# A change to a kernel

A Trainium2 kernel in raw Bass. Each change is traced through the code before it is run; then its result is given, and at the end why.

## The inputs

From the reference program:

~~~python
D_MODEL = 1024
BATCH = 1
SEQ = 1024
DEPTH = 2
SC_GROUPS = 8
SC_GROUP_DIM = 64
SC_WIDTH = SC_GROUPS * SC_GROUP_DIM
CONV_WIDTH = 3
ATT_HEADS = 8
HEAD_DIM = 64
IDX_HEADS = 4
IDX_DIM = 64
TOPK_MAX = 256
Q_BLOCK = 128
ROT_DIM = HEAD_DIM // 4
ROPE_THETA = 500000.0
IDX_SCALE = (IDX_HEADS * IDX_DIM) ** -0.5
ATT_SCALE = HEAD_DIM ** -0.5
SG_GROUPS = 8
SG_GROUP_DIM = 64
SG_WIDTH = SG_GROUPS * SG_GROUP_DIM
SG_CHUNK = 128
GLA_HEADS = 4
GLA_DK = 64
GLA_DV = 128
GLA_RANK = 16
GLA_CHUNK = 64
GATE_NORMALIZER = 16.0
D_FF = 2816
EPS = 1e-6
LN_EPS = 1e-5
N_EVEN = (DEPTH + 1) // 2
N_ODD = DEPTH // 2
EVEN_SIZES = (3 * SC_WIDTH, ATT_HEADS * HEAD_DIM, HEAD_DIM, HEAD_DIM, IDX_HEADS * IDX_DIM, IDX_DIM, IDX_HEADS)
EVEN_COLS = int(sum(EVEN_SIZES))
EVEN_SPLIT = tuple(int(c) for c in np.cumsum(EVEN_SIZES)[:-1])
EVEN_MIX = SC_WIDTH + ATT_HEADS * HEAD_DIM
ODD_COLS = int(sum(ODD_SIZES))
ODD_SPLIT = tuple(int(c) for c in np.cumsum(ODD_SIZES)[:-1])
def setup_inputs(seed: int = 0) -> dict:
    key = jax.random.key(seed)
    ks = iter(jax.random.split(key, 32))
    def nrm(shape, scale):
        return jax.random.normal(next(ks), shape, jnp.float32) * scale
    def gain(shape):
        return 1.0 + nrm(shape, 0.1)
    x = nrm((BATCH, SEQ, D_MODEL), 1.0)
    offsets = jax.random.randint(next(ks), (BATCH, 1), 0, 1024, dtype=jnp.int32)
    positions = jnp.arange(SEQ, dtype=jnp.int32)[None, :] + offsets
    return {
        'x': x,
        'positions': positions,
        'ev_norm': gain((N_EVEN, D_MODEL)),
        'ev_w_in': nrm((N_EVEN, D_MODEL, EVEN_COLS), D_MODEL ** -0.5),
        'sc_conv_w': nrm((N_EVEN, CONV_WIDTH, SC_WIDTH), CONV_WIDTH ** -0.5),
        'q_norm': gain((N_EVEN, HEAD_DIM)),
        'k_norm': gain((N_EVEN, HEAD_DIM)),
        'ev_w_out': nrm((N_EVEN, EVEN_MIX, D_MODEL), EVEN_MIX ** -0.5),
        'od_norm': gain((N_ODD, D_MODEL)),
        'od_w_in': nrm((N_ODD, D_MODEL, ODD_COLS), D_MODEL ** -0.5),
        'sg_ln_g': gain((N_ODD, SG_WIDTH)),
        'sg_ln_b': nrm((N_ODD, SG_WIDTH), 0.1),
        'sg_w': nrm((N_ODD, SG_GROUPS, SG_CHUNK, SG_CHUNK), SG_CHUNK ** -0.5),
        'sg_b': gain((N_ODD, SG_GROUPS, SG_CHUNK)),
        'gla_w_gate': nrm((N_ODD, GLA_RANK, GLA_HEADS * GLA_DK), GLA_RANK ** -0.5),
        'gla_b_gate': nrm((N_ODD, GLA_HEADS * GLA_DK), 0.1),
        'gla_o_norm': gain((N_ODD, GLA_DV)),
        'od_w_out': nrm((N_ODD, ODD_MIX, D_MODEL), ODD_MIX ** -0.5),
        'ffn_norm': gain((DEPTH, D_MODEL)),
        'ffn_w_up': nrm((DEPTH, D_MODEL, 2 * D_FF), D_MODEL ** -0.5),
        'ffn_conv_w': nrm((DEPTH, CONV_WIDTH, 2 * D_FF), CONV_WIDTH ** -0.5),
        'ffn_conv_b': nrm((DEPTH, 2 * D_FF), 0.01),
        'ffn_w_down': nrm((DEPTH, D_FF, D_MODEL), D_FF ** -0.5),
    }
def setup_inputs(seed=0):
    import zlib
    import numpy as np
    out = dict(_drawn_inputs(seed))
    spreads = {}
    factors = {'q_norm': 5.163, 'k_norm': 4.957, 'gla_b_gate': 4.522, 'ffn_conv_b': 6.054}
    for name, (base, spread) in spreads.items():
        noise = np.random.default_rng([zlib.crc32(name.encode()), seed]).standard_normal(out[name].shape)
        drawn = base * np.exp(spread * noise) if base else spread * noise
        out[name] = __import__('jax').numpy.asarray(drawn.astype(out[name].dtype))
    for name, factor in factors.items():
        out[name] = (out[name] * factor).astype(out[name].dtype)
    return out
~~~

## The kernel

This version passes the check below. Parts that the changes do not touch are left out, as marked.

~~~python
from contextlib import ExitStack
import concourse.bass as bass
from concourse import mybir
F32 = mybir.dt.float32
F16 = mybir.dt.float16
I32 = mybir.dt.int32
U8 = mybir.dt.uint8
ALU = mybir.AluOpType
ACT = mybir.ActivationFunctionType
AX_X = mybir.AxisListType.X
P = 128
D = 1024
T = 1024
KT = D // P
NB = T // P
HALF = 512
W_SCALE = 256.0
W_UNSCALE = 1.0 / W_SCALE
# ... lines 19 to 21 left out
HEADS, HD = 8, 64
# ... lines 23 to 40 left out
FT = D_FF // P
# ... lines 42 to 45 left out
BY_DVE = [4, 3]
ACT_GROUPS = [7, 2], [6, 5]
BY_ACT = ACT_GROUPS[1] + ACT_GROUPS[0]
SEARCH = BY_DVE + BY_ACT
# ... lines 50 to 52 left out
VECTOR_MIX_BITS = [at + MIX_EVERY * i for at in (MIX_PROD, MIX_NEAR_TAP, MIX_FAR_TAP, MIX_SECOND, MIX_LOW) for i in range(4)]
SHARED = 2
LOW_AT_BIT = {2: 1, 3: 4, 4: 6, 5: 9, 6: 12, 7: 14, 8: 17, 9: 20, 10: 22, 11: 25}
SEARCH_BEGIN_STEPS = 12
SHARED_BY_DVE = [bit for bit in range(SEARCH_BITS) if bit not in VECTOR_MIX_BITS]
# ... lines 58 to 63 stand in the diff
VEC_AT = {}
_n = 0
for _k, _v in VEC_ROWS.items():
    VEC_AT[_k] = _n
    _n += _v
NVEC = _n
POOL_NORMS = (1, 3)
def build(nc, t, out):
    ctx = ExitStack()
    with ctx:
# ... lines 74 to 80 left out
        xT = sb("xT", [P, KT, T])
# ... lines 82 to 85 left out
        work = sb("work", [P, 4, T])
# ... lines 87 to 97 left out
        arena_all = sb("arena", [P, A_FRONT + A_WORDS])
        arena = arena_all[:, A_FRONT:]
        def view(at, shape, dt=F32):
# ... lines 101 to 110 left out
            elif len(shape) == 3:
# ... lines 112 to 147 left out
        score = [view(8736 + score_at[b], [P * (b + 1)]) for b in range(NB)]
# ... lines 149 to 160 left out
        (S_V, S_CAND, S_COUNT, S_NEG, S_TAKE, S_NEGI, S_NEAR, S_TRY, S_BACK) = range(9)
        srch = sb("srch", [P, 9, 8])
        srch_i = srch[:].bitcast(I32)
# ... lines 164 to 166 left out
        for _c, _b in enumerate(SEARCH):
            _at = sum(P * (x + 1) for x in SEARCH[:_c])
# ... lines 169 to 173 left out
        last_signs = [sign_row[:, _at:_at + P * (SEARCH[0] + 1)], att[:, 1, 256:512].bitcast(F16)] + signs
# ... lines 175 to 235 left out
        w_parts, w_split, unit_done = sem("w_parts"), sem("w_split"), sem("unit_done")
# ... lines 237 to 239 left out
        tok_rms, tok_rstd, tok_normed = rms_ready, rstd_ready, rstd_spread
        hf_ready, hhi_ready, h_ready, h_ready_pool = sem("hf_ready"), sem("hhi_ready"), sem("h_ready"), sem("h_ready_pool")
        tm_done, tm_copied, tm_step, rms9_ready = sem("tm_done"), sem("tm_copied"), sem("tm_step"), sem("rms9_ready")
        tm_roped, tm_high, tm_low = sem("tm_roped"), sem("tm_high"), sem("tm_low")
        tm_turned, tm_evict_act, tm_evict_dve = sem("tm_turned"), sem("tm_evict_act"), sem("tm_evict_dve")
# ... lines 245 to 250 stand in the diff
        top_step, mask_ready = sem("top_step"), sem("mask_ready")
        cand_ready, act_counted = sem("cand_ready"), sem("act_counted")
        s_done, masked_max, exp_done = sem("s_done"), sem("masked_max"), sem("exp_done")
        p_turned, p_hi, p_lo = sem("p_turned"), sem("p_hi"), sem("p_lo")
        pv_done, o_ready = sem("pv_done"), sem("o_ready")
# ... lines 256 to 294 left out
        unit0, ring0 = {}, {}
        nu = nr = 0
        order = [("ev_tm", 8, 0), ("ev_sc", 12, 12), ("ev_out_a", 8, 8), ("ev_out", 8, 10), ("up0", 2, 2), ("plain0", 0, 4),
# ... lines 298 to 301 left out
        for name, count, ring in order:
            unit0[name], ring0[name] = nu, nr
# ... lines 304 to 308 left out
        def woven(kind, i):
            return unit0["down0c_and_tm"] + WOVEN.index((kind, i))
# ... lines 311 to 322 left out
        for _g, (_f0, _nf) in enumerate(GROUPS):
# ... lines 324 to 333 left out
        def group_of(f):
            return max(g for g, (f0, _) in enumerate(GROUPS) if f >= f0)
# ... lines 336 to 444 left out
        def early_pair(m):
            return pair(m % 3 if m < EARLY_ALONE else 0)
# ... lines 447 to 467 left out
        def _(sp):
# ... lines 469 to 510 left out
            def ffn_stream(layer):
# ... lines 512 to 521 left out
                sp.wait_ge(unit_done, ring0[("ev_out", "od_out")[layer]] + 1)
# ... lines 523 to 525 left out
                sp.wait_ge(w_split, unit0[f"up{layer}"] + 2)
# ... lines 527 to 574 left out
        def _(pool):
# ... lines 576 to 588 left out
            G = nc.gpsimd
# ... lines 590 to 626 left out
            def split(n, slot, src, scaled, hi, lo, ring=None, hi_by_act=False, low_at=None):
# ... lines 628 to 630 left out
                if ring is not None:
                    pool.wait_ge(unit_done, ring - 1)
# ... lines 633 to 640 left out
            def split_ring(n, u, words, ring, low_at=None):
                s = u % 2
                split(n, s, stage[:, s, 0:words], w_scaled[:, 0:words], w_hi[:, s, 0:words], w_lo[:, s, 0:words], ring, low_at=low_at)
# ... lines 644 to 671 left out
            def su_first(layer, p):
# ... lines 673 to 677 left out
                if p == 0:
                    pool.wait_ge(w_split, unit0[f"up{layer}"] + 2)
# ... lines 680 to 682 left out
                G.tensor_tensor(sums_a[:, 0, :], up[:, 0, :], up[:, 1, :], ALU.add).then_inc(su_sum, 1)
# ... lines 684 to 720 left out
            def split_woven(down_words):
                for n, (kind, i) in enumerate(WOVEN, unit0["down0c_and_tm"]):
# ... lines 723 to 739 left out
                    else:
# ... lines 741 to 743 left out
                        ring = None if late else ring0["down0c"] + (i if kind == "down" else 6 + i)
                        split(n, s, stage[:, s, 0:words], w_scaled[:, 0:words], hi, lo, ring)
            def ffn_split(layer):
# ... lines 747 to 772 left out
                for m in range(KT):
                    split_ring(unit0["down1c"] + m, m, nf * P, ring0["down1c"] + m)
            for i, k in enumerate(TW_BY_POOL):
# ... lines 776 to 795 left out
                nc.gpsimd.tensor_scalar(mix_hi[:, i, :], work[:, 1, :], 1.0, 1.0, ALU.mult, ALU.mult).then_inc(a_hi, 1)
            for u in range(12):
                split_ring(unit0["ev_sc"] + u, u, 1024, ring0["ev_sc"] + u if u >= 2 else None, LOW_AT_BIT.get(u))
                if u >= 3 and u % 3 == 0:
                    mixer_tap(u // 3 - 1)
                if u >= 3 and u % 3 == 1:
# ... lines 802 to 810 stand in the diff
                pool.wait_ge(ranked, b - 1)
                nc.gpsimd.tensor_scalar(s, s, value, -PENALTY, ALU.is_le, ALU.mult).then_inc(pick_step, 1)
                pool.wait_ge(pick_step, 2 * (b - 2) + 1)
                nc.gpsimd.tensor_tensor(s, s, capped[:, 0:L], ALU.add).then_inc(pick_step, 1)
                pool.wait_ge(pick_step, 2 * (b - 2) + 2)
                nc.gpsimd.tensor_tensor(s[:, 1:L], s[:, 1:L], capped[:, 0:L - 1], ALU.subtract).then_inc(picked, 1)
            split_section("ev_out", 2, 3, words=lambda u: (KT - EARLY_KS) * P)
            split_tail("ev_out", 6, (KT - EARLY_KS) * P)
# ... lines 819 to 824 left out
            pool.wait_ge(w_split, unit0["od_r_b"] + 2)
# ... lines 826 to 833 left out
            for j in range(6):
                n, s = unit0["od_out_a"] + j, j % 2
# ... lines 836 to 838 left out
                if j == 2:
# ... lines 840 to 843 left out
                    pool.wait_ge(unit_done, ring0["od_out_a"])
# ... lines 845 to 852 left out
        def _(pe):
# ... lines 854 to 913 left out
            def first_two_units(n):
                for hf in range(2):
                    for k in range(KT):
                        wait_tile(n, hf, k)
                        for slot in range(2):
# ... lines 919 to 923 left out
                            if hf == 1 and k == KT - 1:
                                last.then_inc(unit_done, 1)
# ... lines 926 to 942 left out
            def tail_units(base, nk, weights, hi, lo, k0, pairs, split_at, between):
                for hf in range(2):
                    for mi in range(2):
# ... lines 946 to 948 left out
                        for k in range(nk):
# ... lines 950 to 953 left out
                            if k == nk - 1:
                                last.then_inc(unit_done, 1)
# ... lines 956 to 968 left out
            def ffn(layer):
                c0 = 2 * FT * layer + 4
                pe.wait_ge(conv_done, c0)
                pe.wait_ge(w_split, unit0[f"up{layer}"] + 2)
# ... lines 973 to 982 left out
                def plain(p):
                    q, s = su_of(layer, p), bank_set(tile_of(p))
                    hi, lo = set_hi[q % 2][4], set_lo[q % 2][4]
                    for g in range(2):
# ... lines 987 to 1000 left out
                        last.then_inc(unit_done, 1)
                plain(FIRST)
                plain(SECOND)
                def down():
# ... lines 1005 to 1007 left out
                    def part(m, k0, k1):
# ... lines 1009 to 1016 left out
                        if k1 == nf:
                            last.then_inc(unit_done, 1)
# ... lines 1019 to 1023 left out
                    pe.wait_ge(w_split, unit0["down0c_and_tm"] + 1 if step == 2 else ready)
                    part(0, 0, nf - 1)
                    pe.wait_ge(w_split, unit0["down0c_and_tm"] + 2 if step == 2 else ready + 1)
# ... lines 1027 to 1029 left out
                    with pe.Fori(0, 2) as i:
                        for mi in range(2):
                            pe.wait_ge(x_added, i * 2 + (at + 3 + mi))
                            pe.wait_ge(w_split, i * (2 * step) + (ready + (2 + mi) * step))
                            three_pass(mi, nf, hid_hi, hid_lo, 0, pair(p0 + mi), True, True).then_inc(unit_done, 1)
# ... lines 1035 to 1094 left out
            def odd():
# ... lines 1096 to 1121 left out
                for u in range(2):
                    pe.wait_ge(otm_copied, NB - 1 + u)
                    pe.wait_ge(w_split, unit0["od_r_b"] + u + 1)
                    three_pass(u, 8, h_hi, h_lo, 0, pair(u), True, True).then_inc(unit_done, 1)
# ... lines 1126 to 1134 left out
                def project_u(i):
# ... lines 1136 to 1139 left out
                    pe.wait_ge(w_split, unit0["od_u"] + i + 1)
                    three_pass(i % 2, 8, h_hi, h_lo, 0, pair(i % 2), True, True).then_inc(unit_done, 1)
# ... lines 1142 to 1182 left out
                def project_kq(i):
# ... lines 1184 to 1190 left out
                    pe.wait_ge(w_split, unit0["od_kq"] + i + 1)
# ... lines 1192 to 1199 left out
                    last.then_inc(unit_done, 1)
# ... lines 1201 to 1214 left out
                def half_unit(piece):
                    j, part = divmod(piece, 2)
                    dst = pair(1 + 2 * (j % 2))
                    if part == 0:
# ... lines 1219 to 1223 left out
                        pe.wait_ge(w_split, unit0["od_out_a"] + j + 1)
# ... lines 1225 to 1230 left out
                    if part == 1:
                        last.then_inc(unit_done, 1)
# ... lines 1233 to 1269 left out
                def out_part(m, k0, k1):
# ... lines 1271 to 1279 left out
                    if k1 == KT:
                        last.then_inc(unit_done, 1)
# ... lines 1282 to 1289 left out
                pe.wait_ge(w_split, unit0["od_out"] + 1)
# ... lines 1291 to 1295 left out
                pe.wait_ge(w_split, unit0["od_out"] + 2)
# ... lines 1297 to 1300 left out
                with pe.Fori(0, 2) as i:
                    for mi in range(2):
                        pe.wait_ge(x_added, i * 2 + (2 + OD_AT + 1 + mi))
                        pe.wait_ge(w_split, i * 2 + (unit0["od_out"] + 3 + mi))
                        three_pass(mi, 4, mix_hi, mix_lo, 4, pair(HEAD_PAIR[mi]), True, True).then_inc(unit_done, 1)
                tail_units(OD_AT, 4, (tail_hi, tail_lo), mix_hi, mix_lo, 4, HEAD_PAIR,
                           [unit0["od_out_b"] + 5 + mi for mi in range(2)],
# ... lines 1308 to 1397 left out
            for n in range(12):
                pe.wait_ge((a_cg, a_prod, a_f)[n % 3], 1)
                if n >= 4:
                    i0, g0 = divmod(n - 4, 3)
                    pe.wait_ge((a_cg, a_prod, a_f)[g0], i0 + (2, 2, 3)[g0])
                pe.wait_ge(w_split, unit0["ev_sc"] + n + 1)
# ... lines 1404 to 1411 stand in the diff
                    for hf in range(2):
                        last = mm(early_pair(m)[:, hf * HALF:(hf + 1) * HALF], w, a[:, k, hf * HALF:(hf + 1) * HALF],
                                  start=(k == 0 and pss == 0), stop=(k == EARLY_KS - 1 and pss == 2))
                if k == EARLY_KS - 1:
                    last.then_inc(unit_done, 1)
            def early_unit(m):
                if m == 0:
                    pe.wait_ge(a_f, 5)
                elif m == 1:
                    pe.wait_ge(a_cg, 5)
                elif m == 2:
                    pe.wait_ge(a_prod, 5)
                else:
                    pe.wait_ge(early_added, EARLY0 + m - 2)
                pe.wait_ge(w_split, unit0["ev_out_a"] + m + 1)
                three_pass(m % 2, EARLY_KS, mix_hi, mix_lo, 0, early_pair(m), True, True).then_inc(unit_done, 1)
            def scores(n):
                b, h = divmod(n, HEADS)
                L = P * (b + 1)
# ... lines 1431 to 1437 stand in the diff
                        last = mm(dst[:, c:min(L, c + HALF)], q_st[:, h, b * P:(b + 1) * P],
# ... lines 1439 to 1444 stand in the diff
                    pe.wait_ge(exp_done, HEADS * b + h + 1)
                for tile in head_tiles[b, h]:
                    _, _, bank, s0, s1 = tiles[tile]
                    if tile >= 3:
                        pe.wait_ge(p_lo, tile - 2)
# ... lines 1450 to 1453 left out
            def weigh(n):
# ... lines 1455 to 1458 left out
                for s in range(b + 1):
                    for pss, (p_, v_) in enumerate(((pT_hi, v_hi), (pT_hi, v_lo), (pT_lo, v_hi))):
                        last = mm(ps[:, 6, h * HD:(h + 1) * HD], p_[:, h % 2, s * P:(s + 1) * P], v_[:, s, :],
                                  start=(s == 0 and pss == 0), stop=(s == b and pss == 2))
                last.then_inc(pv_done, 1)
            for m in range(EARLY_ALONE):
                early_unit(m)
# ... lines 1466 to 1472 stand in the diff
                b, h = divmod(n, HEADS)
                if n in EARLY_PIECES:
                    early_piece(*EARLY_PIECES[n])
                if n + 2 < HEADS * NB:
                    scores(n + 2)
# ... lines 1478 to 1486 left out
            with pe.Fori(0, 3) as i:
                for mi in range(2):
                    pe.wait_ge(x_added, i * 2 + (EV_AT + 1 + mi))
                    pe.wait_ge(w_split, i * 2 + (unit0["ev_out"] + 1 + mi))
                    three_pass(mi, KT - EARLY_KS, mix_hi, mix_lo, EARLY_KS, pair(mi), True, True,
                               {4: (p_lo, len(tiles))} if mi == 0 else {}).then_inc(unit_done, 1)
            tail_units(EV_AT, KT - EARLY_KS, (tail_hi, tail_lo), mix_hi, mix_lo, EARLY_KS, (0, 1),
                       [unit0["ev_out"] + 7 + mi for mi in range(2)],
# ... lines 1495 to 1499 left out
        def _(act):
# ... lines 1501 to 1507 left out
            def square_tokens(b):
# ... lines 1509 to 1511 left out
                A(work[:, b % 2, :], x_tok[:, b, :], ACT.Square, accum_out=rms8[:, b:b + 1]).then_inc(sq_ready, 1)
                act.wait_ge(sq_ready, b + 1)
                A(rms8[:, b:b + 1], rms8[:, b:b + 1], ACT.Sqrt, bias=eps[:, 0:1], scale=1.0 / D).then_inc(tok_rms, 1)
            def su_scale(layer, p):
                q = su_of(layer, p)
                act.wait_ge(su_landed, X0 + 32 * (q + 1))
                A(raw_pair(p), raw_pair(p), ACT.Copy, scale=W_SCALE).then_inc(su_scaled, 1)
            def scale_second(layer, u):
                q = su_of(layer, SECOND)
                act.wait_ge(su_landed, X0 + 32 * (q + 1))
                last = A(raw_of(SECOND, u), raw_of(SECOND, u), ACT.Copy, scale=W_SCALE)
                if u:
                    last.then_inc(su_scaled, 1)
            def first_raw_high(layer, u):
                q = su_of(layer, FIRST)
                act.wait_ge(su_scaled, X0 + q + 1)
                act.wait_ge(unit_done, ring0[f"up{layer}"])
# ... lines 1529 to 1535 left out
            def su_hi_raw(layer, p):
# ... lines 1537 to 1540 left out
                if p < 2:
                    act.wait_ge(unit_done, ring0[f"plain{layer}"] + 2 * p + 2)
# ... lines 1543 to 1553 left out
            def tw_high(k):
                act.wait_ge(x_landed[k], 32)
                A(tw_hi[:, k, :], tw_raw[k], ACT.Copy, scale=W_SCALE).then_inc(tw_hi_made, 1)
# ... lines 1557 to 1560 left out
            def first_high(m):
                hf, k = divmod(m, KT)
                act.wait_ge(hf_ready, m + 1)
                A(h_hi[:, k, hf * HALF:(hf + 1) * HALF], ps[:, 4 + m % 4, :], ACT.Copy,
                  scale=vec[:, VEC_AT["ev_norm"] + k:VEC_AT["ev_norm"] + k + 1]).then_inc(hhi_ready, 1)
# ... lines 1566 to 1586 left out
            def square(n, base, m, mi):
# ... lines 1588 to 1590 left out
                A(work[:, mi, :], xT[:, m, :], ACT.Square).then_inc(sq_ready, 1)
            def square_half(n, base, hf, mi):
                act.wait_ge(x_added, 2 + base + 7 + 2 * hf + mi)
                act.wait_ge(sq_added, sq_base(n) + 5 + mi)
                A(half_of(work[:, mi, :], hf), half_of(xT[:, 6 + mi, :], hf), ACT.Square).then_inc(sq_ready, 1)
            def root(n, hf):
                act.wait_ge(ssq_summed, 2 * (n - 1) + hf + 1)
                A(rms8[:, 4 * hf:4 * hf + 4], ps[:, 6, 4 * hf:4 * hf + 4], ACT.Sqrt, bias=eps[:, 0:1], scale=1.0 / D).then_inc(rms_ready, 1)
# ... lines 1599 to 1614 left out
            def tm_copy(b):
# ... lines 1616 to 1619 left out
                A(sq9[:], src[:, 0:NH_NORM * HD], ACT.Square, scale=W_UNSCALE)
                A(v_hi[:, b, :], src[:, V0:V0 + HD], ACT.Copy, scale=W_UNSCALE)
                A(iw_tok[:, b, :], src[:, IW0:IW0 + IH], ACT.Copy, scale=W_UNSCALE * IDX_SCALE)
                if b >= 2:
                    act.wait_ge(tm_low, b - 1)
                A(tm[:, b % 2, :], src[:, 0:EV_TM], ACT.Copy, scale=W_UNSCALE).then_inc(tm_copied, 1)
            def tm_rms(b):
                act.wait_ge(tm_step, TM_STEPS * b + 1)
                A(rms9[:, b % 2, 0:9], small[:, 16 * (b % 2):16 * (b % 2) + 9], ACT.Sqrt, bias=eps[:, 0:1],
                  scale=1.0 / HD).then_inc(rms9_ready, 1)
            def tm_hi(b):
# ... lines 1631 to 1638 left out
                A(split_keys(par)[:, :, 0], doubled(par), ACT.Copy).then_inc(tm_high, 1)
# ... lines 1640 to 1669 left out
            def mixer_gate(i):
                act.wait_ge(unit_done, ring0["ev_sc"] + 3 * i + 1)
                if i >= 1:
                    act.wait_ge(a_prod, i + 1)
                A(work[:, 0, :], pair(3 * i % 4), ACT.Copy, scale=W_UNSCALE).then_inc(a_cg, 1)
            def mixer_last_tap():
                act.wait_ge(a_prod, 5)
                A(work[:, 2, :], work[:, 1, :], ACT.Copy,
                  scale=vec[:, VEC_AT["sc_conv"] + 11:VEC_AT["sc_conv"] + 12]).then_inc(a_tap, 1)
# ... lines 1679 to 1681 left out
            def sign_count(b):
                c = SEARCH.index(b)
                return A(signs[c - len(BY_DVE)], score[b][:], ACT.Sign, bias=srch[:, S_CAND, c:c + 1],
                         accum_out=srch[:, S_COUNT, c:c + 1])
            for bit in range(SEARCH_BITS):
# ... lines 1687 to 1690 left out
                last.then_inc(act_counted, 1)
                act.wait_ge(cand_ready, 2 * bit + 1)
                for b in ACT_GROUPS[1]:
                    last = sign_count(b)
                last.then_inc(act_counted, 1)
                if bit in MIX_GATE_BITS:
                    mixer_gate(MIX_GATE_BITS.index(bit))
# ... lines 1698 to 1708 stand in the diff
                for tile in head_tiles[b, h]:
                    (hi, lo), turned = turned_parts(tile)
                    act.wait_ge(p_turned, tile + 1)
                    A(hi, turned, ACT.Copy).then_inc(p_hi, 1)
            for n in range(HEADS * NB + 1):
                b, h = divmod(n, HEADS)
                if n < HEADS * NB:
                    act.wait_ge(masked_max, n + 1)
                    A(att[:, h % 2, 0:P * (b + 1)], att[:, h % 2, 0:P * (b + 1)], ACT.Exp, bias=low2[:, h % 2:h % 2 + 1], scale=-1.0,
                      accum_out=sums[:, b % 2, h:h + 1]).then_inc(exp_done, 1)
# ... lines 1719 to 1724 left out
            def residual_squares(base, n):
                with act.Fori(0, 3) as i:
# ... lines 1727 to 1730 left out
            def ffn(layer):
# ... lines 1732 to 1739 left out
                def tap2(f, g):
                    s = bank_set(f)
                    if f < 3:
                        act.wait_ge(unit_done, ring0[f"up{layer}"] + 2 * f + g + 1)
                    if f < 2:
                        act.wait_ge(hid_done, 2 + c0)
                    else:
                        if g:
                            act.wait_ge(hid_f, c0 + f - 1)
                        elif blocked(f - 2):
# ... lines 1750 to 1754 left out
                    A(work[:, 2 * s + g, :], pair(2 * s + g), ACT.Identity, bias=fvec[:, layer, f + (6 + g) * FT:f + (6 + g) * FT + 1],
                      scale=fvec[:, layer, f + (4 + g) * FT:f + (4 + g) * FT + 1]).then_inc(tap2_done, 1)
# ... lines 1757 to 1764 left out
                def highs(f):
# ... lines 1766 to 1769 left out
                    elif f % 2 == 0:
# ... lines 1771 to 1815 left out
                act.wait_ge(unit_done, ring0[f"plain{layer}"] + 4)
# ... lines 1817 to 1841 left out
            def odd():
                norm(2, DOWN_AT[0, len(GROUPS) - 1])
                def gate_silu(i):
                    act.wait_ge(unit_done, ring0[f"od_r_{'ab'[i // 2]}"] + i % 2 + 1)
                    A((r01, r23)[i // 2][:, i % 2, :], pair(i % 2), ACT.Silu, scale=W_UNSCALE).then_inc(go_silu, 1)
# ... lines 1847 to 1851 left out
                def tm(b, par, b1):
                    act.wait_ge(otm_done, b1)
                    after_register_wait()
                    A(vv[:, bass.ds(b, 1), :].rearrange("p a c -> p (a c)"), ps[:, 2 * par, :], ACT.Gelu, scale=W_UNSCALE,
                      accum_out=vstat[:, 0, bass.ds(b, 1)]).then_inc(otm_gelu, 1)
                    A(gv[:, bass.ds(b, 1), :].rearrange("p a c -> p (a c)"), ps[:, 2 * par + 1, :], ACT.Copy,
                      scale=W_UNSCALE).then_inc(otm_copied, 1)
# ... lines 1859 to 1861 left out
                    A(work[:, par, 0:SG], vv[:, bass.ds(b, 1), :].rearrange("p a c -> p (a c)"), ACT.Square,
                      accum_out=vstat[:, 2, bass.ds(b, 1)]).then_inc(otm_sq, 1)
# ... lines 1864 to 1867 left out
                A(vstat[:, 3, :], vstat[:, 2, :], ACT.Sqrt, bias=eps[:, 1:2], scale=1.0 / SG).then_inc(ln_rms, 1)
                gate_silu(2)
                gate_silu(3)
                G = 1.0 / GATE_NORM
                act.wait_ge(glr_done, 1)
                A(glr, ps[0:RANK, 6:8, :].rearrange("p a b -> p (a b)"), ACT.Copy, scale=W_UNSCALE).then_inc(glr_copied, 1)
                for p in range(2):
                    act.wait_ge(z_abs, p + 1)
                    A(work[:, 2 + p, :], pair(2 + p), ACT.Abs, bias=vec[:, VEC_AT["gate_b"] + p:VEC_AT["gate_b"] + p + 1]).then_inc(z_exp, 1)
                    act.wait_ge(z_exp, 3 * p + 1)
                    A(work[:, 2 + p, :], work[:, 2 + p, :], ACT.Exp, scale=-1.0).then_inc(z_exp, 1)
                    act.wait_ge(z_exp, 3 * p + 2)
                    A(work[:, 2 + p, :], work[:, 2 + p, :], ACT.Ln, bias=ones[:, 0:1]).then_inc(z_exp, 1)
                def gate_exps(p):
                    act.wait_ge(dk_diff, p + 1)
                    A(work[:, 2 + p, :], work[:, 2 + p, :], ACT.Exp, scale=G).then_inc(dk_exp, 1)
                    if p == 0:
                        A(qb[0], cum[0], ACT.Exp, scale=G).then_inc(q_exp, 1)
                    A(chunk_decay[:, p, :], cum[p].rearrange("p (n c) -> p n c", c=GC)[:, :, GC - 1], ACT.Exp,
                      scale=G).then_inc(decay_ready, 1)
                for i in range(4):
# ... lines 1889 to 1891 left out
                    act.wait_ge(unit_done, ring0["od_u"] + i + 1)
                    if i >= 1:
                        act.wait_ge(sg_f, i)
                    A(work[:, 0, :], pair(i % 2), ACT.Gelu, scale=W_UNSCALE).then_inc(u_gelu, 1)
                    act.wait_ge(sg_f, i + 1)
                    A(mix_hi[:, i, :], work[:, 1, :], ACT.Copy).then_inc(sg_hi, 1)
                def copy_unit(name, i, dst, scale):
                    act.wait_ge(unit_done, ring0[name] + i + 1)
                    A(dst, pair((0, 3)[i % 2]), ACT.Copy, scale=scale).then_inc(kq_copied, 1)
                def level_exp(n):
                    act.wait_ge(lv_diff, n + 1)
                    A(work[:, n % 2, :], work[:, n % 2, :], ACT.Exp, scale=G).then_inc(lv_exp, 1)
# ... lines 1904 to 1922 left out
                A(qb[1], cum[1], ACT.Exp, scale=G).then_inc(q_exp, 1)
# ... lines 1924 to 1958 left out
                def square_out(h):
                    act.wait_ge(go_done, h + 1)
                    src = pair(HEAD_PAIR[h])
                    for b in range(NB):
                        last = A(stat[:, h % 2, b * P:(b + 1) * P], src[:, b * P:(b + 1) * P], ACT.Square,
                                 accum_out=gla_rms[:, h, b:b + 1])
                    last.then_inc(go_sq, 1)
                    act.wait_ge(go_sq, h + 1)
                    A(gla_rms[:, h, :], gla_rms[:, h, :], ACT.Sqrt, bias=eps[:, 0:1], scale=1.0 / DV).then_inc(go_rms, 1)
# ... lines 1968 to 1980 left out
            def tile_high(i):
# ... lines 1982 to 1984 left out
                A(otw_hi[:, i, :], stage[:, n % 2, :], ACT.Copy, scale=W_SCALE).then_inc(w_parts, 1)
# ... lines 1986 to 1996 left out
        def _(dve):
# ... lines 1998 to 2045 left out
            def conv_vectors():
                dve.wait_ge(vec_turned, 2)
                for layer in range(2):
                    src = ps[:, 4, layer * 176:(layer + 1) * 176]
                    V.tensor_scalar(fvec[:, layer, 0:6 * FT], src[:, 0:6 * FT], W_UNSCALE, None, ALU.mult).then_inc(dve_filled, 1)
                    last = V.tensor_copy(fvec[:, layer, 6 * FT:8 * FT], src[:, 6 * FT:8 * FT])
                last.then_inc(vec_ready, 1)
            def add_square(n, m, src):
                dve.wait_ge(sq_ready, m + (sq_base(n) + 1))
                dve.wait_ge(sq_added, m + sq_base(n))
                V.tensor_tensor(ssq, ssq, work[:, src, :], ALU.add).then_inc(sq_added, 1)
            def add_square_half(n, mi, hf):
                dve.wait_ge(sq_ready, sq_base(n) + 7 + 2 * hf + mi)
                dve.wait_ge(sq_added, sq_base(n) + 6 + 2 * hf + mi)
                V.tensor_tensor(half_of(ssq, hf), half_of(ssq, hf), half_of(work[:, mi, :], hf), ALU.add).then_inc(sq_added, 1)
# ... lines 2061 to 2142 left out
            def tm_sum(b):
                dve.wait_ge(tm_copied, b + 1)
                V.tensor_reduce(small[:, 16 * (b % 2):16 * (b % 2) + 9], sq9[:].rearrange("p (h d) -> p h d", d=HD), AX_X,
                                ALU.add).then_inc(tm_step, 1)
            def tm_rotate(b):
# ... lines 2148 to 2155 left out
                dve.wait_ge(rms9_ready, b + 1)
# ... lines 2157 to 2173 left out
            def tm_lo(b):
                par = b % 2
                dve.wait_ge(tm_high, b + 1)
# ... lines 2177 to 2185 left out
            def add_index(b, *heads):
                L = P * (b + 1)
                for h in heads:
# ... lines 2189 to 2193 left out
                    else:
                        dve.wait_ge(idx_added, n)
                        V.scalar_tensor_tensor(out=score[b][:], in0=relu_buf[:, n % 2, 0:L], scalar=iw_tok[:, b, h:h + 1],
                                               in1=score[b][:], op0=ALU.mult, op1=ALU.add).then_inc(idx_added, 1)
# ... lines 2198 to 2238 left out
            def search_begin():
# ... lines 2240 to 2255 left out
                V.tensor_scalar(srch_i[:, S_CAND, allc], srch_i[:, S_V, allc], 1 << 30, None, ALU.bitwise_or).then_inc(cand_ready, 1)
# ... lines 2257 to 2270 left out
            def search_bit(bit, between):
# ... lines 2272 to 2282 left out
                dve.wait_ge(act_counted, 2 * bit + 1)
# ... lines 2284 to 2289 left out
                dve.wait_ge(act_counted, 2 * bit + 2)
# ... lines 2291 to 2294 left out
            def resolve_limits():
# ... lines 2296 to 2307 left out
                V.tensor_scalar(srch[:, S_V, allc], srch[:, S_TRY, allc], -1.0, None, ALU.mult).then_inc(cand_ready, 1)
# ... lines 2309 to 2320 left out
            def resolve_room():
                dve.wait_ge(act_counted, 2 * SEARCH_BITS + 1)
# ... lines 2323 to 2327 left out
            def rank_equal(b):
                c, L = SEARCH.index(b), P * (b + 1)
                ts_(V.tensor_scalar(equal_row[:, 0:L], score[b], srch[:, S_BACK, c:c + 1], PENALTY, ALU.is_equal, ALU.mult))
            def rank_scan(b, part, parts):
                c, at, end = SEARCH.index(b), P * (b + 1) * part // parts, P * (b + 1) * (part + 1) // parts
                if part == 0 and b >= 4:
                    dve.wait_ge(picked, b - 3)
                ins = V.tensor_tensor_scan(work[:, b % 2, at:end], equal_row[:, at:end],
                                           srch[:, S_COUNT, c:c + 1].broadcast_to([P, end - at]),
                                           work[:, b % 2, at - 1:at] if part else 0.0, ALU.add, ALU.min)
# ... lines 2338 to 2345 left out
            def mixer_prod(i):
                dve.wait_ge(unit_done, ring0["ev_sc"] + 3 * i + 2)
# ... lines 2348 to 2350 left out
                V.scalar_tensor_tensor(out=work[:, 1, :], in0=pair((3 * i + 1) % 4), scalar=W_UNSCALE, in1=work[:, 0, :],
                                       op0=ALU.mult, op1=ALU.mult).then_inc(a_prod, 1)
            def mixer_tap(i, j):
# ... lines 2354 to 2358 left out
                V.scalar_tensor_tensor(out=work[:, 2, s:], in0=work[:, 1, 0:T - s], scalar=vec[:, tap + 4 * j + i:tap + 4 * j + i + 1],
                                       in1=work[:, 2, s:], op0=ALU.mult, op1=ALU.add).then_inc(a_step, 1)
            def mixer_second(i):
                dve.wait_ge(a_step, 2 * i + 2)
                dve.wait_ge(unit_done, ring0["ev_sc"] + 3 * i + 3)
                V.scalar_tensor_tensor(out=work[:, 1, :], in0=pair((3 * i + 2) % 4), scalar=W_UNSCALE, in1=work[:, 2, :],
# ... lines 2365 to 2368 left out
            def add_early(m):
                dve.wait_ge(unit_done, ring0["ev_out_a"] + m + 1)
                V.scalar_tensor_tensor(out=xT[:, m, :], in0=early_pair(m), scalar=W_UNSCALE, in1=xT[:, m, :],
                                       op0=ALU.mult, op1=ALU.add).then_inc(early_added, 1)
# ... lines 2373 to 2390 left out
            def attend(n0, n1):
                for n in range(n0, n1):
                    b, h = divmod(n, HEADS)
                    if n < HEADS * NB:
# ... lines 2395 to 2400 left out
                        V.tensor_tensor_reduce(att[:, h % 2, 0:L], score_banks(b, h)[:, 0:L], score[b][:], -ATT_SCALE,
                                               -CAUSAL_FILL, ALU.add, ALU.min, low2[:, h % 2:h % 2 + 1]).then_inc(masked_max, 1)
# ... lines 2403 to 2421 left out
            add_early(0)
            resolve_limits()
            add_early(1)
            count_part(S_TRY, 0)
            add_early(2)
# ... lines 2427 to 2436 stand in the diff
                if n == 5:
                    mixer_low(3)
                m, k = EARLY_PIECES.get(n - 1, (0, 0))
                if k == EARLY_KS - 1:
                    add_early(m)
# ... lines 2442 to 2448 stand in the diff
                    V.scalar_tensor_tensor(out=xT[:, m, :], in0=pair(pair0 + step * mi), scalar=W_UNSCALE, in1=xT[:, m, :],
                                           op0=ALU.mult, op1=ALU.add).then_inc(x_added, 1)
                with dve.Fori(0, 3) as i:
                    for mi in range(2):
                        add_tile(i * 2 + mi, mi)
# ... lines 2454 to 2459 left out
            def ffn(layer):
# ... lines 2461 to 2466 left out
                def top_sum(n):
                    out_, a, b, op = ((n22, n22, n12, ALU.subtract), (n12, n12, n11, ALU.subtract),
                                      (n11, n22, n11, ALU.add), (n21, n21, n11, ALU.subtract))[n]
# ... lines 2470 to 2472 left out
                def cross(p, step):
# ... lines 2474 to 2482 left out
                    V.tensor_tensor(out_, a, b, ALU.add).then_inc(cross_step, 1)
                def conv(f, taps=None):
                    for g in taps or ((0, 1) if f < 3 else (1, 0)):
# ... lines 2486 to 2488 left out
                        for j in (1, 0):
                            t0, tap = 2 - j, f + (2 * j + g) * FT
                            V.scalar_tensor_tensor(out=acc[:, t0:], in0=y[:, 0:T - t0], scalar=fvec[:, layer, tap:tap + 1],
                                                   in1=acc[:, t0:], op0=ALU.mult,
                                                   op1=ALU.add).then_inc(conv_step if j else conv_done, 1)
# ... lines 2494 to 2500 left out
                def low(f, op, src, last=False, two=False):
# ... lines 2502 to 2508 left out
                    elif f % 2 and op in (B21, T2):
# ... lines 2510 to 2524 left out
                def chain_end(f):
# ... lines 2526 to 2531 left out
                    elif f % 2:
# ... lines 2533 to 2542 left out
                    elif not late(f):
# ... lines 2544 to 2548 left out
                def add_tiles(p, u):
# ... lines 2550 to 2553 left out
                    V.scalar_tensor_tensor(out=xT[:, m, :], in0=pair(2 * bank_of(p) + u), scalar=W_UNSCALE, in1=xT[:, m, :],
                                           op0=ALU.mult, op1=ALU.add).then_inc(x_added, 1)
# ... lines 2556 to 2614 left out
            def odd():
# ... lines 2616 to 2631 left out
                for b in range(NB):
# ... lines 2633 to 2635 left out
                    V.tensor_tensor(vv[:, b, :], vv[:, b, :], ln_b, ALU.add).then_inc(vv_ready, 1)
# ... lines 2637 to 2640 left out
                for p in range(2):
                    gb = vec[:, VEC_AT["gate_b"] + p:VEC_AT["gate_b"] + p + 1]
                    dve.wait_ge(z_done, p + 1)
                    V.tensor_scalar(cum[p], pair(2 + p), gb, 0.0, ALU.add, ALU.min).then_inc(z_abs, 1)
                dve.wait_ge(keep_step, 2)
                for p in range(2):
# ... lines 2647 to 2649 left out
                    V.tensor_tensor_scan(cum[p], keep, cum[p], 0.0, ALU.mult, ALU.add).then_inc(cum_ready, 1)
# ... lines 2651 to 2654 left out
                for i in range(4):
# ... lines 2656 to 2658 left out
                    V.tensor_tensor(work[:, 1, :].rearrange("p (c t) -> p c t", t=P),
                                    pair(2 + i % 2).rearrange("p (c t) -> p c t", t=P),
                                    sg_bias[:, i, :].unsqueeze(1).broadcast_to([P, NB, P]), ALU.add).then_inc(sg_step, 1)
# ... lines 2662 to 2666 left out
                def states(p):
# ... lines 2668 to 2670 left out
                    for n in range(NCH - 1):
                        dve.wait_ge(state_step, NCH * p + n + 1)
                        V.scalar_tensor_tensor(out=state[:, p, n + 1, :], in0=state[:, p, n, :], scalar=chunk_decay[:, p, n:n + 1],
                                               in1=pair(2 * p + n % 2)[:, n // 2 * P:(n // 2 + 1) * P],
                                               op0=ALU.mult, op1=ALU.add).then_inc(state_step, 1)
# ... lines 2676 to 2739 left out
                def add_half(j):
                    dve.wait_ge(unit_done, ring0["od_out_a"] + j + 1)
                    V.scalar_tensor_tensor(out=xT[:, 2 + j, :], in0=pair(1 + 2 * (j % 2)), scalar=W_UNSCALE, in1=xT[:, 2 + j, :],
                                           op0=ALU.mult, op1=ALU.add).then_inc(half_added, 1)
# ... lines 2744 to 2827 left out
~~~

## The check

Each version is built for the chip and then run in the instruction-level simulator with its race detector on. The run must end, and the outputs must be finite and agree with the reference within bounds. A version can fail by a data race, a semaphore race, a deadlock, NaN or inf, wrong values, a read of memory that it has not written, or a refusal by the build. The simulator fills memory that was never written with NaN and refuses most reads of bytes that still belong to an earlier tile.

## Change 1, to the kernel above

~~~diff
--- before.py
+++ after.py
@@ -58,6 +58,8 @@
 SIGN_BIT = -2 ** 31
 EARLY_KS = 3
 EARLY_ALONE = 6
+EARLY_BY_VECTOR = 3
+COPY_ROWS = {3: 3, 4: 0, 5: 3}
 EARLY_PIECES = {2 + 2 * i: (EARLY_ALONE + i // EARLY_KS, i % EARLY_KS) for i in range((8 - EARLY_ALONE) * EARLY_KS)}
 OUT_AFTER = 4
 VEC_ROWS = {"ev_norm": 8, "od_norm": 8, "ffn_norm": 16, "sc_conv": 12, "gate_b": 2, "o_norm": 1}
@@ -245,6 +247,8 @@
         rope_step, rope_act = sem("rope_step"), sem("rope_act")
         half_added, HALF0 = rope_step, ROPE_STEPS
         early_added, EARLY0 = rope_act, 7
+        early_copied, COPIED0 = rms9_ready, NB
+        copy_added, COPY_ADDED0 = tm_high, NB
         gate_high, GATE_HIGH0 = pos_turned, 1
         gate_low, GATE_LOW0 = gain_made, 2
         idx_done, relu_ready, idx_added = sem("idx_done"), sem("relu_ready"), sem("idx_added")
@@ -802,9 +806,19 @@
                     mixer_high(u // 3 - 1)
             split_ring(unit0["ev_out_a"], 0, EARLY_KS * P, ring0["ev_out_a"])
             split_ring(unit0["ev_out_a"] + 1, 1, EARLY_KS * P, ring0["ev_out_a"] + 1)
-            with pool.Fori(0, 3) as i:
+            with pool.Fori(0, 1) as i:
                 for u in range(2):
                     split_ring(unit0["ev_out_a"] + 2 + u + i * 2, u, EARLY_KS * P, ring0["ev_out_a"] + 2 + u + i * 2)
+            def add_copied(m):
+                pool.wait_ge(early_copied, COPIED0 + m - EARLY_BY_VECTOR + 1)
+                nc.gpsimd.tensor_tensor(xT[:, m, :], xT[:, m, :], work[:, COPY_ROWS[m], :], ALU.add).then_inc(copy_added, 1)
+            split_ring(unit0["ev_out_a"] + 4, 0, EARLY_KS * P, ring0["ev_out_a"] + 4)
+            split_ring(unit0["ev_out_a"] + 5, 1, EARLY_KS * P, ring0["ev_out_a"] + 5)
+            add_copied(3)
+            split_ring(unit0["ev_out_a"] + 6, 0, EARLY_KS * P, ring0["ev_out_a"] + 6)
+            add_copied(4)
+            split_ring(unit0["ev_out_a"] + 7, 1, EARLY_KS * P, ring0["ev_out_a"] + 7)
+            add_copied(5)
             for b in range(2, NB):
                 c, L = SEARCH.index(b), P * (b + 1)
                 s, value, capped = score[b], srch[:, S_BACK, c:c + 1], work[:, b % 2, :]
@@ -1404,8 +1418,10 @@
                 three_pass(n % 2, 8, h_hi, h_lo, 0, pair(n % 4), True, True).then_inc(unit_done, 1)
             pe.wait_ge(a_mix, EARLY_KS)
             def early_piece(m, k):
-                if k == 0:
-                    pe.wait_ge(early_added, EARLY0 + m)
+                if k == 0 and m == EARLY_ALONE:
+                    pe.wait_ge(early_copied, COPIED0 + 1)
+                elif k == 0:
+                    pe.wait_ge(early_added, EARLY0 + EARLY_BY_VECTOR + m - EARLY_ALONE)
                     pe.wait_ge(w_split, unit0["ev_out_a"] + m + 1)
                 wh, wl = (k_of(w[:, m % 2, :], EARLY_KS)[:, k, :] for w in (w_hi, w_lo))
                 for pss, (w, a) in enumerate(((wh, mix_hi), (wh, mix_lo), (wl, mix_hi))):
@@ -1431,7 +1447,7 @@
                 if n >= 2:
                     pe.wait_ge(masked_max, n - 1)
                 if n == 4 * HEADS:
-                    pe.wait_ge(early_added, EARLY0 + KT)
+                    pe.wait_ge(early_added, EARLY0 + KT - EARLY_ALONE + EARLY_BY_VECTOR)
                 dst = score_banks(b, h)
                 for c in range(0, L, HALF):
                     for rows in (k_hh, k_ll):
@@ -1439,6 +1455,8 @@
                                   rows[:, c:min(L, c + HALF)], start=(rows is k_hh), stop=(rows is k_ll))
                 last.then_inc(s_done, 1)
             def turn(b, h):
+                if b == 0 and h == 0:
+                    pe.wait_ge(early_copied, COPIED0 + 3)
                 if h is None:
                     pe.wait_ge(o_ready, b + 1)
                 else:
@@ -1466,7 +1484,7 @@
             pe.wait_ge(a_cg, 5)
             pe.wait_ge(a_prod, 5)
             pe.wait_ge(a_f, 6)
-            pe.wait_ge(early_added, EARLY0 + EARLY_ALONE)
+            pe.wait_ge(early_copied, COPIED0 + 2)
             scores(0)
             scores(1)
             for n in range(HEADS * NB):
@@ -1698,11 +1716,21 @@
                 if bit == MIX_PROD + 3 * MIX_EVERY:
                     mixer_last_tap()
             act.wait_ge(cand_ready, 2 * SEARCH_BITS + 2)
-            for c, b in enumerate(SEARCH):
-                last = A(last_signs[c], score[b][:], ACT.Sign, bias=srch[:, S_V, c:c + 1],
-                         accum_out=srch[:, S_CAND, c:c + 1])
-            last.then_inc(act_counted, 1)
+            def copy_early(m):
+                if m - EARLY_BY_VECTOR >= 2:
+                    act.wait_ge(copy_added, COPY_ADDED0 + m - EARLY_BY_VECTOR - 1)
+                act.wait_ge(unit_done, ring0["ev_out_a"] + m + 1)
+                A(work[:, COPY_ROWS[m], :], early_pair(m), ACT.Copy, scale=W_UNSCALE).then_inc(early_copied, 1)
+            def last_sign_sums(columns):
+                for c in columns:
+                    last = A(last_signs[c], score[SEARCH[c]][:], ACT.Sign, bias=srch[:, S_V, c:c + 1], accum_out=srch[:, S_CAND, c:c + 1])
+                return last
+            last_sign_sums(range(0, 2))
+            copy_early(3)
+            last_sign_sums(range(2, len(SEARCH))).then_inc(act_counted, 1)
+            copy_early(4)
             mixer_last_high()
+            copy_early(5)
             def evict(b, h):
                 if h is not None and HEADS * b + h >= 2:
                     act.wait_ge(pv_done, HEADS * b + h - 1)
@@ -2427,10 +2455,9 @@
             mixer_second(3)
             count_part(S_TRY, 1)
             resolve_take()
-            for m in range(3, EARLY_ALONE):
-                add_early(m)
             attend(0, 2)
             resolve_room()
+            dve.wait_ge(copy_added, COPY_ADDED0 + 2)
             rank(2)
             for n in range(2, HEADS * NB + 2):
                 attend(n, n + 1)
@@ -2442,7 +2469,8 @@
             V.memset(small[:, 59:60], 0.0).then_inc(x_added, 2)
             output(NB - 1)
             evict(NB - 1, None)
-            dve.wait_ge(early_added, EARLY0 + KT)
+            dve.wait_ge(early_added, EARLY0 + KT - EARLY_ALONE + EARLY_BY_VECTOR)
+            dve.wait_ge(copy_added, COPY_ADDED0 + 3)
             def residual(name, n, pair0=0, step=1):
                 def add_tile(m, mi):
                     dve.wait_ge(unit_done, m + (ring0[name] + 1))
~~~

### Trace

1. The hunks in order.
 - Constants: `EARLY_BY_VECTOR = 3`, `COPY_ROWS = {3: 3, 4: 0, 5: 3}`, the rows of `work` that take copies.
 - Names: `early_copied` is `rms9_ready` from base 8, and `copy_added` is `tm_high` from base 8.
 - Pool: the loop over `ev_out_a` units 2 to 7 becomes one trip (units 2, 3), then units 4 to 7 unrolled, with `add_copied(3)`, `(4)`, `(5)` between, writing `xT[:, 3..5, :]`.
 - PE: `early_piece` start waits, the `n == 4 * HEADS` wait, a wait in `turn(0, 0)`, and the wait before `scores(0)`.
 - ACT: `copy_early(3..5)` from PSUM `early_pair(m)` to `work`; the last sign sums are cut in two.
 - DVE: `add_early(3..5)` removed; waits on `copy_added` and `early_added` altered.

2. Do the borrowed semaphores stand at their bases? ACT's `tm_rms` increments `rms9_ready` once per block and DVE waits `b + 1`, so eight blocks give 8. `tm_hi` ends with `.then_inc(tm_high, 1)`, met by `dve.wait_ge(tm_high, b + 1)`, so 8 again. The copies then give 9, 10, 11 on the first. The Pool adds give 9, 10, 11 on the second. The old waits go no higher than 8, and the token work precedes the search, so no old wait can be met by a new increment. Other uses of these two in omitted lines cannot be checked.

3. Counts on `early_added`, base 7. DVE now adds tiles 0, 1, 2 (8, 9, 10), then 6 and 7 (11, 12). `early_unit` 3, 4, 5 wait for 8, 9, 10, all reached. `early_piece(7, 0)` waits for 7 + 3 + 7 - 6 = 11, the add of tile 6. The wait at n = 32 and the tail wait ask for 7 + 8 - 6 + 3 = 12. These counts agree.

4. PSUM reuse. Unit 3 is in pair 0, unit 4 in pair 1, unit 5 in pair 2. Piece 6 overwrites pair 0 and waits for `early_copied` 9, copy 3. Before `scores(0)` PE waits for 10, so pairs 0 and 1 are read out. `turn(0, 0)` waits for 11, which frees pair 2. Would scores of block 0 touch pair 2? `score_banks` is not printed in full, so that one remains unseen. Both ACT and DVE read these pairs here, through semaphores that come from PE.

5. Rows of `work`. Row 3 takes copy 3, then copy 5. `copy_early(5)` waits `copy_added >= 8 + 5 - 3 - 1 = 9`, the Pool add of tile 3, so the first data is read before it is replaced. Row 0 takes copy 4. Its last earlier reader is `mixer_prod(3)`, and ACT's `mixer_last_tap` waits `a_prod` 5 beforehand. The next writer of row 0 is `rank(2)`, through `work[:, b % 2, at:end]`. It sits behind `dve.wait_ge(copy_added, COPY_ADDED0 + 2)`, the add of tile 4. `rank(3)` writes row 1, which takes no copy. Other tenants of row 3 may be in omitted lines; `sign_row` reaches offset 3072 plus 640 fp16 columns, which is more than one row of 1024 words, so it is not row 3 alone.

6. Operand rules. ACT reads fp32 PSUM and writes fp32 SBUF, scaled by `W_UNSCALE`, the factor `add_early` used. Pool reads and writes SBUF only; the Trainium skill's PSUM page forbids it PSUM, and none is named. The residual adds to tiles 3 to 5 come after `dve.wait_ge(copy_added, COPY_ADDED0 + 3)`.

7. Can the new waits close a cycle? Pool's split of unit 4 needs unit 2 finished, and unit 5 needs unit 3. `add_copied(3)` needs ACT, which needs unit 3 and `cand_ready` from `resolve_limits`; DVE reaches that after `add_early(0)`. Unit 5 on PE needs `early_added` 10, that is `add_early(2)`, ahead of any new DVE wait. Split 6 needs unit 4, split 7 needs unit 5, all before scores. `mixer_last_high` depends on `mixer_second(3)`, also earlier on DVE. DVE's `resolve_room` needs `act_counted`, given after `copy_early(3)`. No cycle.

8. The sign sums keep their column order, 0 and 1, then 2 to 5, and the increment stays on the last of them. ScalarE's queue is strict FIFO by the PSUM page, and the `act_counted` count is unchanged.

9. The wait that lost its branch. Before, `if k == 0` covered both `early_added` and `pe.wait_ge(w_split, unit0["ev_out_a"] + m + 1)`. Now the `w_split` line is under `elif k == 0:`, so piece (6, 0) runs without it. It reads `w_hi[:, 0, :]` and `w_lo[:, 0, :]`, written by Pool's split of unit 6. Is that write ordered some other way?
 - Pool order is add 3, split 6, add 4, split 7, add 5. The explicit waits on PE reach `early_copied` 11. On Pool, copy 5 depends on nothing later than `copy_added` 9, add 3, which is ahead of split 6. That chain does not cover it.
 - Another chain goes through DVE. It stops at `copy_added` 10, add 4, after split 6, before `rank(2)` and `attend(2, 3)`. If PE at n = 2 already depends on something DVE makes from `attend(2)` on, split 6 is ordered.
 - PE reaches piece (6, 0) at n = 2, after the `turn` calls of n = 0 and 1. `weigh` reads `pT_lo`, which must wait for DVE's low part. ACT's loop is `range(HEADS * NB + 1)`, and DVE's goes to `HEADS * NB + 2`, so the low part appears to trail by two: the low part of head 0 in `attend(2)`.
 - With `weigh(0)` called at PE n = 1, it waits for that `p_lo`, hence for `copy_added` 10.

10. A correction on the strength of step 9: the call of `weigh` and the low part in `attend` are in omitted lines, so this order is read from the loop bounds, not from the statements. It also needs Pool's add 4 increment to stand for completion of split 6 before it. The GPSIMD page says that cores start their next share independently, but each instruction completes when all eight are done. On each core the shares go in order, so add 4 completing on all cores places split 6 before it. `m == 7` keeps its own `w_split` wait.

11. Weighing. The counts, row reuse and PSUM releases close on printed lines. The one exposed access is PE's read of unit 6's weights without its wait. The two-head lag between DVE's masked maximum and its low part, behind `dve.wait_ge(copy_added, COPY_ADDED0 + 2)`, most likely orders it. If the lag is one head, the result is a data race on `w_hi`/`w_lo` slot 0. The forecast is a narrow pass, with that race as the main alternative.

Verdict before the run: it passes the check (chance of passing: 52 in 100).

### Result

The version failed with a data race.

~~~text
RaceCondition: Single-core race (core 0)
READ(arena) without proper synchronization with prior op WRITE(arena) which is Pool instruction #118, but this READ is only synchronized with Pool instructions through #116.
Prior Instruction I-1014 :  PL TensorScalarPtr out=[dt.float16@arena_set:[[52288, 128], [1, 384]]] in=[dt.float32@stage_set:[[2048, 128], [1, 384]], 256, 1] op0=AluOpType.mult reverse0=False op1=AluOpType.mult reverse1=False apply_transpose=False is_tensor_scalar_addr=False is_scalar_tensor_tensor=False is_tensor_tensor_scan=False negate_second_output=False  update:S[w_parts]++1
Current Instruction I-4262 :  PE Matmult wait:S[rms9_ready]>=9 out=[dt.float32@ps_set:[[4096, 128], [1, 512]]] in=[dt.float16@arena_set+31808:[[52288, 128], [1, 512]], dt.float16@arena_set:[[52288, 128], [1, 128]]] start_tensor_calc=True stop_tensor_calc=False tile_size=(128, 128) tile_position=(0, 0) 
~~~

## Trying a fix

Step 9 found it: piece (6, 0), the matmul that waits `rms9_ready` >= 9, reads `arena` written by Pool #118, whose update is `w_parts`, while PE is ordered only through #116. That branch must again wait for unit 6's `w_split`; the branch of piece 7 still does.

~~~diff
--- before.py
+++ after.py
@@ -1421,4 +1421,5 @@
                 if k == 0 and m == EARLY_ALONE:
                     pe.wait_ge(early_copied, COPIED0 + 1)
+                    pe.wait_ge(w_split, unit0["ev_out_a"] + m + 1)
                 elif k == 0:
                     pe.wait_ge(early_added, EARLY0 + EARLY_BY_VECTOR + m - EARLY_ALONE)
~~~

The wait is the one the kernel had before, with the same count, so both weight halves of unit 6 are ordered before pieces (6, 0) to (6, 2). Pool reaches split 6 after `add_copied(3)`, which needs only copy 3 and earlier units, so no cycle appears. The remaining risk is a fault this race hid, above all an unprinted tenant of row 3 of `work` or of PSUM pair 2. A pass is the likelier end. Chance of passing: 82 in 100.

The patched version failed with a data race.

~~~text
RaceCondition: Single-core race (core 0)
WRITE(work) without proper synchronization with prior op READ(work) which is Pool instruction #124, but this WRITE is only synchronized with Pool instructions through #123.
Prior Instruction I-1028 :  PL TensorTensor wait:S[rms9_ready]>=11 out=[dt.float32@xT_set+5120:[[8192, 128], [1, 1024]]] in=[dt.float32@xT_set+5120:[[8192, 128], [1, 1024]], dt.float32@work_set+3072:[[4096, 128], [1, 1024]]] op=AluOpType.add  update:S[tm_high]++1
Current Instruction I-18734 : DVE TensorTensor wait:S[pv_done]>=8 out=[dt.float32@work_set+3072:[[4096, 128], [1, 512]]] in=[dt.float32@ps_set+3072:[[4096, 128], [1, 512]], dt.float32@small_set+40:[[64, 128], [1, 8], [0, 64]]] op=AluOpType.mult  update:S[o_ready]++1
~~~

### A second try, on top of the first

The first try's cause was right: that race is gone, and another that it hid shows. Pool #124 is `add_copied(5)`: it waits `rms9_ready` >= 11, reads `work` from word 3072, which is row 3, and updates `tm_high` to 11. DVE's multiply from PSUM bank 6, likely the first eviction, waits `pv_done` >= 8 and writes 512 words of row 3. Before it DVE has waited only for `copy_added` 10, `COPY_ADDED0 + 2`, which is add 4. `COPY_ROWS` gives row 3 to copy 5, so that line brought the hazard in. DVE must wait for 11 first. The branch at `n == 5` serves: `pv_done` 8 needs head 7's exponent, hence DVE's masked maximum of head 7, which comes after it. Waiting there leaves the rank of block 2 free of add 5.

~~~diff
--- before.py
+++ after.py
@@ -2464,4 +2464,5 @@
                 attend(n, n + 1)
                 if n == 5:
+                    dve.wait_ge(copy_added, COPY_ADDED0 + 3)
                     mixer_low(3)
                 m, k = EARLY_PIECES.get(n - 1, (0, 0))
~~~

Count 11 is the last that Pool gives here, after its read of row 3, so the eviction is ordered. Add 5 needs copy 5, split 7 and PE's unit 5, none of which needs DVE past `mixer_second(3)` by the printed lines, so no deadlock is expected. The run already went through the first heads without another report. A later conflict that this race hid remains possible, yet the copies have no further reader, so a pass is likely. Chance of passing: 85 in 100.

The patched version passed the check.

The pass confirms both repairs together; the patched version was not run on a chip. Both cure their faults: the `w_split` wait restores a lost guard, and `copy_added` 11 keeps the write of row 3 behind add 5. The second stands earlier than the hazard needs: it also puts `mixer_low(3)` and the masked maxima of heads 6 and 7 behind add 5, though only the eviction writes row 3 in the race reported. That copy 5 needs nothing later of DVE, and that `pv_done` 8 needs the exponent of head 7, rest partly on left-out lines. The tail's wait for 11 is now redundant.

## Why change 1 failed

Weights first. Before the change `if k == 0` put the `w_split` wait in front of every first piece. After it piece (6, 0) kept only a wait for `early_copied` 9. The count of 11 that `turn(0, 0)` waits for reaches back only to the add of tile 3, ahead of split 6.

Row 3 of `work` next. Before the change DVE added tiles 3 to 5 straight from PSUM, so Pool had no read of row 3 there. A read by another engine has to be finished before its row is written, and a wait for 10 on `copy_added` says nothing of the add that gives 11.

The deciding rule is the same for both and lies in the code and the messages: no wait reached the earlier access. A chip is exposed too. The Trainium skill's architecture page says engines run in parallel and synchronize only through semaphores, so PE could load old weights into tile 6, and DVE could overwrite copy 5 before Pool has added it.

The trace in hindsight. Step 9 found the lost wait, then excused it: "the low part appears to trail by two" and "With `weigh(0)` called at PE n = 1, it waits for that `p_lo`". Both were assumed from loop bounds, and step 10 admitted this without withdrawing the pass. The first race shows that the two do not both hold, since together they would have put PE behind `copy_added` 10 and so behind split 6.

Printed lines gave no such chain. Piece (6, 0) runs at n = 2 before `scores(4)`. The latest scores before it, `scores(3)`, wait only for `masked_max` 2, made by `attend(0, 2)`, ahead of DVE's wait for `copy_added` 10. `turn` waits for `p_lo` only `if tile >= 3`, and the waits at the head of `weigh` are left out. A deleted guard was plain in the diff.

Step 5 followed row 3 only as far as copy 5 replacing copy 3. It did not ask who writes the row after copy 5, beyond leaving other tenants to omitted lines. The second race is that tenant, DVE's multiply from PSUM. The printed lines did show that DVE's wait for 11 stands only after the whole attention loop. Step 11 then said that row reuse and PSUM releases "close on printed lines", against steps 4 and 5.

The inference that `sign_row` is "not row 3 alone" was unsupported too: neither its backing nor its dtype is printed. The counts in step 3 recount correctly.

To carry over. When a change puts a new branch in front of a guarded block, list each wait left in each branch. For a branch that loses a producer's wait, accept only a substitute chain made of waits that can be quoted and that stand before the read. When a change lends a buffer row to a new copy, look for the next writer of the row after the last copy, and count that an open question while it lies in left-out lines.
